# A change to a kernel

A Trainium2 kernel in raw Bass. Each change is traced through the code before it is run; then its result is given, and at the end why.

## The inputs

From the reference program:

~~~python
D_MODEL = 2048
BATCH = 1
SEQ = 512
DEPTH = 1
MIX_W = D_MODEL
ATT_W = MIX_W // 2
HEAD_DIM = 128
N_ATT_HEADS = ATT_W // HEAD_DIM
CONV_W = MIX_W // 4
CONV_TAPS = 3
POOL_W = MIX_W - ATT_W - CONV_W
POOL_WINDOWS = (2, 4, 8, 16)
POOL_GROUP = POOL_W // len(POOL_WINDOWS)
Q_BLOCK = 128
LN_EPS = 1e-5
DEEPNORM_ALPHA = (2 * DEPTH) ** 0.25
DEEPNORM_BETA = (8 * DEPTH) ** -0.25
IN_WIDTHS = (ATT_W, ATT_W, ATT_W, ATT_W, N_ATT_HEADS,
             CONV_W, CONV_W, CONV_W, CONV_W, POOL_W, POOL_W)
IN_W = sum(IN_WIDTHS)
IN_SPLITS = tuple(sum(IN_WIDTHS[:i + 1]) for i in range(len(IN_WIDTHS) - 1))
CHUNK = 64
D_MIX = D_MODEL
ATTN_WIDTH = D_MIX // 2
SSD_WIDTH = D_MIX - ATTN_WIDTH
ATTN_HEAD_DIM = 128
ATTN_Q_HEADS = ATTN_WIDTH // ATTN_HEAD_DIM
ATTN_KV_HEADS = 2
ROPE_THETA = 500000.0
ROPE_PARTIAL_DIV = 4
IDX_HEADS = 16
IDX_HEAD_DIM = 64
IDX_TOPK_MAX = 256
SSD_HEAD_DIM = 64
SSD_HEADS = SSD_WIDTH // SSD_HEAD_DIM
SSD_GROUPS = 4
SSD_STATE = 128
SSD_CONV = 4
def setup_inputs(seed=0):
    out = dict(first_inputs(seed))
    for name, value in second_inputs(seed + 1).items():
        if name != "x":
            out[name + "_2"] = value
    return out
def setup_inputs(seed=0):
    import zlib
    import numpy as np
    out = dict(_drawn_inputs(seed))
    spreads = {}
    factors = {'pool_scale': 4.027, 'conv_b_2': 8.0, 'd_skip_2': 2.692, 'ln_b_2': 5.569}
    for name, (base, spread) in spreads.items():
        noise = np.random.default_rng([zlib.crc32(name.encode()), seed]).standard_normal(out[name].shape)
        drawn = base * np.exp(spread * noise) if base else spread * noise
        out[name] = __import__('jax').numpy.asarray(drawn.astype(out[name].dtype))
    for name, factor in factors.items():
        out[name] = (out[name] * factor).astype(out[name].dtype)
    return out
~~~

## The kernel

This version passes the check below. Parts that the changes do not touch are left out, as marked.

~~~python
from contextlib import ExitStack, contextmanager
import concourse.bass as bass
from concourse import mybir
import numpy as np
P = 128
S = 512
D = 2048
QB = S // P
KT = D // P
UNIT = 1024
UK = UNIT // P
HEADS = 8
# ... lines 13 to 24 left out
T_POOL = T_CONV + 4 * 4
T_BACK1 = T_POOL + 2 * 4
T_MISC = T_BACK1 + 22
# ... lines 28 to 38 left out
ROW_UNITS = [[2, 3, 4, 6, 5, 7], [2, 3, 4, 6, 7, 5]]
BACK_TILES = 22
# ... lines 41 to 48 stand in the diff
for _name, _n in (("b_f", 1), ("conv_w", 12), ("pool_scale", 4), ("conv_w2", 64), ("conv_b2", 16),
                  ("dt_bias", 1), ("a_log", 1), ("d_skip", 8), ("norm_w", 8), ("inv_count", 16), ("ln1_g", KT), ("ln1_b", KT)):
    PC[_name] = NPAR
    NPAR += _n
class Steps:
    def __init__(self, eng, sem):
        self.eng, self.sem, self.n, self.off = eng, sem, 0, 0
# ... lines 56 to 60 left out
    def loop(self, start, end, per):
# ... lines 62 to 67 left out
        self.n = n0 + per * (end - start)
def at(i, n=1):
# ... lines 70 to 76 stand in the diff
    ACT, ALU, AX = mybir.ActivationFunctionType, mybir.AluOpType, mybir.AxisListType.X
    MULT, ADD, SUB, MIN, MAX = ALU.mult, ALU.add, ALU.subtract, ALU.min, ALU.max
# ... lines 79 to 82 left out
    with ExitStack() as ctx:
        def sb(name, shape, dt=fp32):
            return ctx.enter_context(nc.sbuf_tensor(name, shape, dt))
        def sem(name):
            return ctx.enter_context(nc.semaphore(name))
        planes_hi = sb("planes_hi", [P, KT, S], fp32r)
        planes_lo = sb("planes_lo", [P, KT, S], fp32r)
        feats_at = nc.sbuf_base
        feats = sb("feats", [P, KT, S])
        raw_at = nc.sbuf_base
        raw = sb("raw", [P, 4, UNIT])
        w_hi = sb("w_hi", [P, 4, UNIT], fp32r)
        w_lo = sb("w_lo", [P, 4, UNIT], fp32r)
# ... lines 96 to 104 left out
        gT = sb("gT", [P, S])
        gate = sb("gate", [P, S])
# ... lines 107 to 113 left out
        probsT = sb("probsT", [P, QB, S])
# ... lines 115 to 142 left out
                   nc.alloc_sbuf_tensor_at("late_hi1", [P, UNIT], fp32r, offset=vN_at)]
        late_lo = [[nc.alloc_sbuf_tensor_at(f"late_lo{blk}{i}", [P, UNIT], fp32r, offset=a + i * 4 * UNIT)
# ... lines 145 to 150 stand in the diff
        q_lo = nc.alloc_sbuf_tensor_at("q_lo", [P, S], fp32r, offset=spare + 4 * S)
# ... lines 152 to 164 left out
        q2_hi = nc.alloc_sbuf_tensor_at("q2_hi", [P, S - P], fp32r, offset=gT_at)
        q2_lo = nc.alloc_sbuf_tensor_at("q2_lo", [P, S - P], fp32r, offset=probsT_at + 3 * 4 * S)
        causal = rope_q[:, 1, :]
        cum_rows = rope_q[:, 0, :]
        poolw = probsT[:, 0, :].rearrange("p (g d) -> p g d", g=4)
        gamma = probsT[:, :, :].rearrange("p a b -> p (a b)")
        beta = wide[:, :]
        gamma1 = [kT[:, 0, :], kT[:, 1, :], rope_q[:, 0, :], rope_q[:, 1, :]]
        beta1 = [vN[:, 0, :, :].rearrange("p j n -> p (j n)"), vN[:, 1, :, :].rearrange("p j n -> p (j n)"), qT, vT]
        xdt = wide[:, 0:1024].rearrange("p (c f) -> p c f", c=QB)
        states = wide[:, 1024:2048].rearrange("p (c f) -> p c f", c=QB)
        resid = [bias, probs]
        fg_raw = vN[:, 0, 0, :].rearrange("p (k c) -> p k c", k=KT)
# ... lines 178 to 195 left out
        SQ = [tmp[:, :], probsT[:, 2, :]]
        QI = [probs[:, 0, :], probs[:, 1, :], probs[:, 2, :], probs[:, 3, :], probsT[:, 0, :], probsT[:, 1, :],
              feats[:, 0, :], feats[:, 1, :]]
        RELU = [[vT, qT, gate], [bias[:, 0, :], vN[:, 0, :, :].rearrange("p j n -> p (j n)"), probsT[:, 3, :]]]
        banks = [ctx.enter_context(nc.psum_tensor(f"bank{i}", [P, S], fp32)) for i in range(8)]
# ... lines 201 to 207 stand in the diff
        def relu_of(t, i, half):
            return RELU[half][0 if t < NARROW else i - 1]
        def scores_of(t, i, half):
            return [B[3], O][half] if t <= NARROW else SCORES[half][i - 1]
        raw_loaded = [sem(f"raw_loaded{s}") for s in range(4)]
        hi_ready, lo_ready, unit_used = sem("hi_ready"), sem("lo_ready"), sem("unit_used")
        acc_taken = sem("acc_taken")
# ... lines 215 to 221 left out
        plane_hi, planes_ready = sem("plane_hi"), sem("planes_ready")
# ... lines 223 to 229 left out
        feat_done = sem("feat_done")
        qk_hi, qk_ready, v_high, pT_high = sem("qk_hi"), sem("qk_ready"), sem("v_high"), sem("pT_high")
        k2_high, k2_ready, q2_high, q2_ready = sem("k2_high"), sem("k2_ready"), sem("q2_high"), sem("q2_ready")
# ... lines 233 to 238 stand in the diff
        var_ready, root_ready, rstd_ready = sem("var_ready"), sem("root_ready"), sem("rstd_ready")
# ... lines 240 to 244 left out
        decay_kept, decay_loaded = sem("decay_kept"), [[sem(f"decay_loaded{of}{r}") for r in range(4)] for of in range(2)]
# ... lines 246 to 264 left out
        def _(sp):
# ... lines 266 to 268 left out
            def load_x(c):
                k0, k1 = X_CUTS[c]
                sp.dma_start(feats[:, k0:k1, :], x_t[:, k0:k1, :]).then_inc(x_loaded[c], 16)
            sp.dma_start(raw[:, 2, 0:S], stream[0:1, :, 0:S].rearrange("u p n -> p (u n)")).then_inc(half_loaded, 16)
            load_x(1)
            load_x(2)
            sp.dma_start(raw[:, 2, S:UNIT], stream[0:1, :, S:UNIT].rearrange("u p n -> p (u n)")).then_inc(raw_loaded[2], 16)
# ... lines 276 to 282 left out
            sp.wait_ge(planes_ready, UK + 4)
            load(1, 2)
            load(1, 3)
            def load_next(m, s, made=0):
                sp.wait_ge(lo_ready, 4 * m + s - 7)
                load(m, s, made)
            first_pair = 2 * T_BACK1 - 2
            MADE = SUMS_TO - SUMS_FROM
            def load_pair(u):
                sp.wait_ge(feat_done, HEADS) if u == 0 else sp.wait_ge(sums_stored, 64 * u)
                for src, dst in zip((first_pair, stream.shape[0] - 4, first_pair + 4, first_pair + 8), pair_units):
# ... lines 294 to 304 stand in the diff
                if n == SUMS_FROM:
                    sp.wait_ge(sums_stored, 64 * 4)
                sp.wait_ge(lo_ready, 4 * m + s - 7)
                sp.dma_start(raw[:, s, :], sums_dram[n - SUMS_FROM:n - SUMS_FROM + 1, :, :].rearrange("u p n -> p (u n)"))\
                    .then_inc(raw_loaded[s], 16)
            def load_decay(g, of, bufs):
                for r in range(4):
                    row = SSD_HEADS * of + 4 * g + r
                    sp.dma_start(bufs[r], decay_dram[row:row + 1, :].to_broadcast([P, S])).then_inc(decay_loaded[of][r], 16)
            m0, p0 = tile_at(T_SSD, 6)
            m_misc = tile_at(T_MISC, 0)[0]
# ... lines 316 to 327 left out
            for s in (2, 3):
                sp.wait_ge(lo_ready, end_value(0, s + 2))
# ... lines 330 to 333 left out
            for g in range(GROUPS):
                for u in range(12):
                    if u == 2 * p0:
                        if g:
                            sp.wait_ge(ssd_mm, MM_STEPS * (g - 1) + 9)
                        else:
                            sp.wait_ge(decay_kept, 32)
# ... lines 341 to 347 left out
            sp.wait_ge(rows_stored, STORED[1])
        @block.gpsimd
        def _(pool):
# ... lines 351 to 360 left out
            step(nc.gpsimd.memset(last_row[:, :], 0.0))
# ... lines 362 to 370 stand in the diff
                        low_part(m, s)
            def rope_k(g):
                k, sines = kT[:, g, :], (vT, gT)[g][:, :]
# ... lines 374 to 378 left out
            def end_low_parts(blk):
                for v in LAST_ORDER:
                    s = end_slot(blk, v)
                    pool.wait_ge(hi_ready, end_value(blk, v))
                    if v >= 6:
                        ins = nc.gpsimd.tensor_sub(late_lo[blk][v - 6][:, :], raw[:, s, :], late_hi[v - 6][:, :].bitcast(fp32))
                    else:
# ... lines 386 to 392 stand in the diff
            low_part(m_misc, 2)
            low_part(m_misc, 3)
            m0 = tile_at(T_KV, 2)[0] + 1
            low_parts(m_misc + 1, m0)
# ... lines 397 to 403 left out
        def _(pe):
# ... lines 405 to 409 left out
            def project_first():
                parts = {0: 1, 4: 2, UK: 3}
                for e in range(KT):
# ... lines 413 to 415 left out
                    pe.wait_ge(plane_hi, e + 1)
                    hi, lo = w_hi[:, 2 + u, P * k:P * k + P], w_lo[:, 2 + u, P * k:P * k + P]
# ... lines 418 to 421 left out
                    pe.wait_ge(planes_ready, e + 1)
                    last = mm(ACC[1][:, :], hi, planes_lo[:, e, :], False, e == KT - 1)
                    if e % 4 == 3:
                        if e == 3:
                            pe.wait_ge(fg_loaded, 16)
                        for j in range(4):
                            part = mm(M[32 * j:32 * j + HEADS, :], fg_raw[:, e - 3 + j, :], feats[:, e - 3 + j, :],
                                      e == 3, e == KT - 1)
                            if e == KT - 1:
                                part.then_inc(fg_done, 1)
                last.then_inc(unit_used, 2)
            def project(tile, acc_before, planes_cut=None, after={}):
# ... lines 434 to 436 left out
                for u in range(2):
                    s = 2 * p + u
                    pe.wait_ge(lo_ready, 4 * m + s - 3)
                    for k in range(UK):
# ... lines 441 to 443 left out
                        hi, lo = w_hi[:, s, P * k:P * k + P], w_lo[:, s, P * k:P * k + P]
# ... lines 445 to 451 left out
            def project_half(tile, half, acc_before=None, after_unit={}):
# ... lines 453 to 456 left out
                for u in range(2):
# ... lines 458 to 460 left out
                    for k in range(UK):
# ... lines 462 to 464 left out
                        hi, lo = w_hi[:, s, P * k:P * k + P], w_lo[:, s, P * k:P * k + P]
# ... lines 466 to 527 left out
            for h in range(1, HEADS):
                a = h - 1
                first = T_HEAD1 + 4 * h
# ... lines 531 to 549 left out
            def pool_window(g):
                pe.wait_ge(pool_in, 4 - g)
                mm(O[:, :], poolw[:, g, :], tmp[:, :]).then_inc(pool_done, 1)
# ... lines 553 to 557 left out
            def back_products(blk, db, n, s, k, r, end):
                e, rows, o = BACK_ORDER[blk][n], slice(P * r, P * r + P), BACK_SETS[blk][db % 2][r][:, :]
                if db == 3 and n >= 12:
                    hi, lo = late_hi[n // 2 - 6][:, S * k:S * k + S], late_lo[blk][n // 2 - 6][:, S * k:S * k + S]
                else:
                    hi, lo = w_hi[:, s, S * k:S * k + S], w_lo[:, s, S * k:S * k + S]
                mm(o, planes_hi[:, e, rows], hi, n == 0, False)
                mm(o, planes_hi[:, e, rows], lo, False, False)
# ... lines 566 to 593 stand in the diff
                                    rows = slice(P * i + (2 * P if of == "A22" else 0), P * i + (2 * P if of == "A22" else 0) + P)
# ... lines 595 to 601 stand in the diff
                                last = mm(dst[i][:, :], a_lo, hi, False, end, not fresh)
# ... lines 603 to 605 left out
            def project_back(blk, first, after_unit, after_row_block):
                if blk == 0:
# ... lines 608 to 614 stand in the diff
                            s = 2 * p + u
                            pe.wait_ge(lo_ready, 4 * m + s - 3)
                            for k in range(2):
                                n = 4 * q + 2 * u + k
                                if db == 0:
                                    pe.wait_ge(planes_ready, (16 if blk == 0 else 48) + n + 1)
                                for r in range(QB):
                                    last = back_products(blk, db, n, s, k, r, n == KT - 1)
                            last.then_inc(unit_used, 1)
                            if db == 0 and 2 * q + u in after_unit:
                                after_unit[2 * q + u]()
                for r in range(QB):
                    for v in ROW_UNITS[blk]:
                        m, p = tile_at(first, BLOCK3[blk] + v // 2)
                        s = 2 * p + v % 2
                        if r == 0:
                            pe.wait_ge(lo_ready, end_value(blk, v) if v >= 4 else 4 * m + s - 3)
                        for k in range(2):
                            last = back_products(blk, 3, 2 * v + k, s, k, r, v == ROW_UNITS[blk][-1] and k == 1)
                        if r == QB - 1:
                            last.then_inc(unit_used, 1)
                        elif v == ROW_UNITS[blk][-1]:
                            last.then_inc(rows_summed, 1)
                        if (r, v) in after_row_block:
                            after_row_block[r, v]()
            def turn_rows(r, blocks=range(4)):
                pe.wait_ge(rows_scaled, r + 1)
                pe.wait_ge(rest_scaled, r + 1)
                if r == 0:
                    pe.wait_ge(rows_taken, 12)
                for b in blocks:
                    if r == 1:
                        pe.wait_ge(rows_taken, 14) if b < 2 else pe.wait_ge(planes_ready, 32 + b - 1)
                    if r == 2:
                        pe.wait_ge(rows_taken, 15)
                        pe.wait_ge(planes_ready, 32 + (4 if b < 3 else 4 + 3))
                    if r == 3:
                        if b < 2:
                            pe.wait_ge(rows_taken, 16)
                        pe.wait_ge(planes_ready, 32 + (8 if b < 2 else 8 + b - 1))
# ... lines 655 to 661 stand in the diff
            project_half(tile_at(T_MISC, 0), 0, T_MISC - SK - 1)
# ... lines 663 to 674 left out
            def spread_decay():
                pe.wait_ge(prep_ready, 1)
                mm(O[:, 0:64], last_row[:, :], ecumN[:, :, :].rearrange("p c h -> p (c h)")).then_inc(decay_spread, 1)
            def idx_scores(t, i):
# ... lines 679 to 688 left out
                for half in range(2):
                    lanes = slice(64 * half, 64 * half + 64)
                    bank = scores_of(t, i, half)
                    if t == NARROW + 1 and bank is M:
                        pe.wait_ge(ssd_exp, EXP_STEPS * (GROUPS - 1) + 5)
                    mm(bank[:, 0:n], QI[t][lanes, P * i:n], k_idx[lanes, 0:n]).then_inc(idx_scored, 1)
# ... lines 695 to 780 left out
            def attn_start2(g, h_ready):
# ... lines 782 to 784 left out
                for i in range(1, QB):
                    n, rows = P * (i + 1), slice(P * (i - 1), P * i)
# ... lines 787 to 802 left out
        def _(act):
            step = Steps(act, act_steps)
            def signal(ins, s, value):
                ins.then_inc(s, 1)
                act.wait_ge(s, value)
# ... lines 808 to 810 left out
            def round_unit(m, s, value=None, used=None):
                act.wait_ge(unit_used, 4 * m + s - 3 if used is None else used)
                act.wait_ge(raw_loaded[s], 16 * m if s < 2 else 16 * (m + 1))
                signal(nc.scalar.activation(w_hi[:, s, :], raw[:, s, :], ACT.Copy), hi_ready,
                       4 * m + s - 3 if value is None else value)
            def round_end(blk):
                for v in LAST_ORDER:
                    t, s, value = (T_BACK1, T_BACK2)[blk] + BLOCK3[blk] + v // 2, end_slot(blk, v), end_value(blk, v)
# ... lines 819 to 822 left out
                    if blk:
                        act.wait_ge(rows_taken, 16 + 8)
                    else:
                        act.wait_ge(unit_used, 2 * (T_BACK1 + BLOCK2[0]))
# ... lines 827 to 846 left out
            def load_cum_row(a):
# ... lines 848 to 857 stand in the diff
            act.dma_start(par[:, :], params).then_inc(par_loaded, 16)
            def round_qk(h, j):
                dst, src = ((q_hi[:, :], qT[:, :]), (k_hi[:, :], kT[:, 0, :]))[j]
                signal(nc.scalar.activation(dst, src, ACT.Copy), qk_hi, 2 * h + j + 1)
# ... lines 862 to 914 left out
            for h in range(1, HEADS):
# ... lines 916 to 928 left out
                act.wait_ge(feat_done, h)
# ... lines 930 to 933 left out
            def conv_tiles(j):
                for k, dst in enumerate((qT[:, :], kT[:, 0, :], vT[:, :], gate[:, :])):
                    t = tile_at(T_CONV, k, j, 4)
                    turn_round(t)
                    if k == 0:
                        act.wait_ge(feat_done, HEADS + j)
                    take(t, dst, T_CONV + 4 * j + k + 1, ACT.Silu if k == 3 else ACT.Copy)
            for k, dst in enumerate((qT[:, :], kT[:, 0, :], vT[:, :], gate[:, :])):
                t = tile_at(T_CONV, k)
                turn_round(t)
                if k == 3:
                    act.wait_ge(feat_done, HEADS)
# ... lines 946 to 948 left out
            act.wait_ge(feat_done, HEADS)
            act.dma_start(poolw, pool_w).then_inc(poolw_loaded, 16)
            with step.loop(1, 4, 0) as j:
                conv_tiles(j)
            for n in range(4):
                t = tile_at(T_POOL, 2 * n)
                turn_round(t)
                act.wait_ge(feat_done, HEADS + 4 + n)
                take_gate(t, T_POOL + 2 * n + 1)
                t = tile_at(T_POOL, 2 * n + 1)
# ... lines 959 to 987 stand in the diff
                        if n == KT - 1:
                            turn_round(tile_at(first, 0))
                            turn_round(tile_at(first, 1))
                            act.wait_ge(feat_done, 16 * (blk + 1))
                        cut_hi(BACK_ORDER[blk][n], 16 + 32 * blk + n + 1)
                        if n in after_cut:
                            after_cut[n]()
                def load_resid(db):
                    act.dma_start(resid[db % 2][:, :, :],
                                  rows_in[:, S * db:S * db + S].rearrange("(m p) d -> p m d", p=P))\
                        .then_inc(resid_loaded[db % 2], 16)
# ... lines 999 to 1021 stand in the diff
                        act.dma_start(gamma1[db][:, :], ln1[0:1, cols].to_broadcast([P, S])).then_inc(ln1_loaded[db], 16)
# ... lines 1023 to 1037 stand in the diff
                load_table(ACT.Sqrt)
                def root(r):
# ... lines 1040 to 1052 left out
                def cut_turned(r, blocks=range(4)):
                    for b in blocks:
                        n, bank = 4 * r + b + 1, TURNED[r][b]
# ... lines 1056 to 1240 left out
        def _(dve):
            V = nc.vector
            step = Steps(dve, dve_steps)
            def signal(ins, s, value):
                ins.then_inc(s, 1)
                dve.wait_ge(s, value)
            def stt(o, a, scalar, b, op0, op1):
                return V.scalar_tensor_tensor(out=o, in0=a, scalar=scalar, in1=b, op0=op0, op1=op1)
            def waited():
                dve.sem_inc(waits_passed, 1)
            def col(name, i=0):
                return par[:, at(PC[name] + i)]
# ... lines 1253 to 1256 left out
            def cut_back(blk, start, end):
                for n in range(start, end):
                    cut_lo(BACK_ORDER[blk][n], 16 + 32 * blk + n + 1)
# ... lines 1260 to 1350 left out
            def conv_mixer(j):
                dve.wait_ge(acc_taken, T_CONV + 4 * j + 4)
# ... lines 1353 to 1368 left out
                sum_pair(j)
# ... lines 1370 to 1396 stand in the diff
                    dst = bufs[lev % 2]
# ... lines 1398 to 1400 left out
                step(stt(tmp[:, :], src[:, 16:16 + S], 1.0 / w, padded[:, 16:16 + S], MULT, SUB))
# ... lines 1402 to 1425 stand in the diff
                    step(V.bn_stats(stats[:, r, db, :], dst))
# ... lines 1427 to 1464 stand in the diff
                    step(V.bn_stats(stats[:, r, db, :], feats[:, 4 * r + db, :]))
# ... lines 1466 to 1471 left out
                def norm_rows(r):
                    for i in range(len(NORM_CUTS[r]) - 1):
                        c0, c1 = NORM_CUTS[r][i], NORM_CUTS[r][i + 1]
                        part = norm_part(r, i)
# ... lines 1476 to 1481 left out
                def row_done(r):
                    if r < QB - 1:
                        dve.wait_ge(rows_summed, (QB - 1) * blk + r + 1)
                    else:
                        dve.wait_ge(unit_used, 2 * (first + BACK_LAST[blk]))
                    take_rows(3, r)
                    signal(V.bn_aggr(mv[:, r, :], stats[:, r, :, :]), var_ready, 4 * blk + r + 1)
                def scale_rest(r):
                    part = half_row(r, 1)
# ... lines 1491 to 1498 left out
                def cut_turned(r, blocks=range(4)):
                    for b in blocks:
                        n = 32 + 4 * r + b + 1
                        dve.wait_ge(plane_hi, n)
# ... lines 1503 to 1581 left out
            for c in range(QB):
                chunk, end = slice(P * c, P * c + P), P * c + P - 1
# ... lines 1584 to 1847 left out
def back_units(w, order):
    w = w.reshape(KT, P, 4, S)[np.asarray(order)]
    return w.reshape(KT // 2, 2, P, 4, S).transpose(3, 0, 2, 1, 4).reshape(32, P, UNIT)
def kernel(**inputs):
# ... lines 1852 to 1860 left out
    for j in range(4):
# ... lines 1862 to 1868 stand in the diff
    xbc_tiles = []
# ... lines 1870 to 1914 left out
~~~

## The check

Each version is built for the chip and then run in the instruction-level simulator with its race detector on. The run must end, and the outputs must be finite and agree with the reference within bounds. A version can fail by a data race, a semaphore race, a deadlock, NaN or inf, wrong values, a read of memory that it has not written, or a refusal by the build. The simulator fills memory that was never written with NaN and refuses most reads of bytes that still belong to an earlier tile. The race detector takes semaphore waits and drains, with what follows from them, as order. Queue order serves between TensorE's matmuls and transposes, except in the row-tile case below; on another engine it does not order a compute instruction's write after an earlier compute instruction's read, whatever the distance. It also counts as data races, when nothing orders them, two engines on one PSUM bank and 32-partition quadrant, reads included; two matmuls from different row tiles of one tiling mode into one bank and quadrant; and two Pool instructions in which different Q7 cores both read or both write the same 16 partitions, the cores being counted from each operand's start partition. A wait on an engine's compute instruction covers its earlier compute instructions. Most reads of SBUF or PSUM bytes last written under another tensor's name are refused, padding included.

## Change 1, to the kernel above

~~~diff
--- before.py
+++ after.py
@@ -41,8 +41,11 @@
 BLOCK2 = [14, 8]
 BLOCK3 = [BLOCK2[0] + 4, BLOCK2[1] + 4]
 BACK_LAST = [BLOCK3[0] + 4, BLOCK3[1] + 4]
-SEVEN = ["A11", "A12", "S2", "S3", "S1", "A22", "S4"]
+SEVEN = ["A11", "A12", "A22", "S2", "S3", "S1", "S4"]
+SPLIT = range(5, 2 * BLOCK2[0], 2)
 SUMS_FROM, SUMS_TO = 8, 24
+SUMS = ["S3", "S2", "S1", "S4"]
+SUMMED = [("S3", 0), ("S3", 1), ("S1", 0), ("S2", 0), ("S1", 1), ("S2", 1), ("S4", 0), ("S4", 1)]
 X_CUTS = [(0, 1), (1, 2)] + [(k, k + 2) for k in range(2, KT, 2)]
 PC = {}
 NPAR = 0
@@ -70,7 +73,8 @@
     return bass.ds(i, n)
 def tile_at(first, n, i=0, per=0):
     return (first + n) // 2 + i * (per // 2), (first + n) % 2
-BACK_ORDER = [list(range(12)) + [14, 15, 12, 13], list(range(4)) + list(range(8, 16)) + list(range(4, 8))]
+WEIGHT_ORDER = list(range(12)) + [15, 14, 13, 12]
+BACK_ORDER = [list(range(KT)), list(range(4)) + list(range(8, 16)) + list(range(4, 8))]
 EARLY = [8, 4]
 def block_kernel(nc, x_t, x_rows, w_fg, stream, params, pool_w, ln1, ln2, rope_idx, rope_qk, out):
     fp32, fp32r = mybir.dt.float32, mybir.dt.float32r
@@ -145,6 +149,8 @@
                     for i in range(2)] for blk, a in ((0, qT_at), (1, raw_at + 2 * 4 * UNIT))]
         sum_hi = [nc.alloc_sbuf_tensor_at(f"sum_hi{i}", [P, UK, S // 2], fp32r, offset=a) for i, a in enumerate((kT_at, wide_at))]
         sum_lo = [nc.alloc_sbuf_tensor_at(f"sum_lo{i}", [P, UK, S // 2], fp32r, offset=a) for i, a in enumerate((qT_at, probsT_at))]
+        SUM_AT = {"S3": (0, slice(0, S // 2), sum_hi[1]), "S2": (UK, slice(S // 2, S), sum_hi[0]),
+                  "S1": (0, slice(S // 2, S), sum_hi[0]), "S4": (UK, slice(0, S // 2), sum_hi[1])}
         pair_units = [t[:, 2 * i:2 * i + 2, :].rearrange("p a b -> p (a b)") for t in (bias, probs) for i in range(2)]
         spare = feats_at + HEADS * 4 * S
         q_hi = nc.alloc_sbuf_tensor_at("q_hi", [P, S], fp32r, offset=spare)
@@ -201,7 +207,7 @@
         ACC, B, O, M = banks[0:2], banks[2:6], banks[6], banks[7]
         SETS = [B, [ACC[1], ACC[0], O, M]]
         BACK_SETS = [SETS, SETS[::-1]]
-        FROM_LEFT, FROM_ALL, LOWER = [B[2], B[3]], [O, M], [B[0], B[1]]
+        BANKS_OF = {"A11": B[2:4], "S3": B[2:4], "A12": B[0:2], "A22": [O, M], "S4": [O, M], "S2": [ACC[1], ACC[0]], "S1": [ACC[1], ACC[0]]}
         TURNED = [B, [ACC[1], ACC[0], B[0], B[1]], [B[2], B[3], O, B[0]], [M, B[1], B[2], B[3]]]
         SCORES = [[B[1], B[2], B[3]], [B[0], O, M]]
         NARROW = 4
@@ -233,6 +239,7 @@
         v_turned, v_ready = sem("v_turned"), sem("v_ready")
         pair_loaded, sums_made, sums_stored = sem("pair_loaded"), sem("sums_made"), sem("sums_stored")
         planes_summed, sum_cut, sums_ready, parts_taken = sem("planes_summed"), sem("sum_cut"), sem("sums_ready"), sem("parts_taken")
+        split_ready = sem("split_ready")
         pool_in, pool_done = sem("pool_in"), sem("pool_done")
         resid_loaded = [sem("resid_loaded0"), sem("resid_loaded1")]
         ln_loaded, rows_taken = sem("ln_loaded"), sem("rows_taken")
@@ -294,11 +301,13 @@
                     sp.dma_start(dst, stream[src + u:src + u + 1, :, :].rearrange("u p n -> p (u n)")).then_inc(pair_loaded, 16)
             def store_sums(u):
                 sp.wait_ge(sums_made, u + 1)
-                for k, src in zip((0, 2, 3, 1), pair_units):
+                for k, src in zip((1, 3, 0, 2), pair_units):
                     sp.dma_start(sums_dram[4 * k + u:4 * k + u + 1, :, :].rearrange("u p n -> p (u n)"), src).then_inc(sums_stored, 16)
             def load_back(tile, u):
                 m, s = tile // 2, 2 * (tile % 2) + u
                 n = 2 * (tile - T_BACK1) + u
+                if n - 4 in SPLIT:
+                    sp.wait_ge(split_ready, SPLIT.index(n - 4) + 1)
                 if not SUMS_FROM <= n < SUMS_TO:
                     load_next(m, s, MADE if n >= SUMS_TO else 0)
                     return
@@ -362,9 +371,9 @@
             select(last_row[:, :], ALU.not_equal, 1.0, -(P - 1), [[0, P]], 1)
             step(nc.gpsimd.memset(padded[:, 0:16], 0.0))
             nc.gpsimd.memset(ones[:, :], 1.0).then_inc(consts, 1)
-            def low_part(m, s):
+            def low_part(m, s, count=1):
                 pool.wait_ge(hi_ready, 4 * m + s - 3)
-                nc.gpsimd.tensor_sub(w_lo[:, s, :], raw[:, s, :], w_hi[:, s, :].bitcast(fp32)).then_inc(lo_ready, 1)
+                nc.gpsimd.tensor_sub(w_lo[:, s, :], raw[:, s, :], w_hi[:, s, :].bitcast(fp32)).then_inc(lo_ready, count)
             def low_parts(start, end):
                 with pool.Fori(start, end) as m:
                     for s in range(4):
@@ -386,7 +395,17 @@
                         ins = nc.gpsimd.tensor_sub(w_lo[:, s, :], raw[:, s, :], w_hi[:, s, :].bitcast(fp32))
                     ins.then_inc(lo_ready, 1)
             m_misc = tile_at(T_MISC, 0)[0]
-            low_parts(1, m_misc - 1)
+            low_parts(1, T_BACK1 // 2)
+            low_part(T_BACK1 // 2, 0)
+            low_part(T_BACK1 // 2, 1)
+            for n in range(2 * BLOCK2[0]):
+                tile = T_BACK1 + n // 2
+                if n not in SPLIT:
+                    low_part(tile // 2, 2 * (tile % 2) + n % 2, 2 if n + 1 in SPLIT else 1)
+            tile = T_BACK1 + BLOCK2[0]
+            low_part(tile // 2, 2)
+            low_part(tile // 2, 3)
+            low_parts(tile // 2 + 1, m_misc - 1)
             low_part(m_misc - 1, 0)
             low_part(m_misc - 1, 1)
             end_low_parts(0)
@@ -566,28 +585,27 @@
                 return mm(o, planes_lo[:, e, rows], hi, False, end)
             def project_seven(first, after_unit):
                 for n, of in enumerate(SEVEN):
+                    if of == "A22":
+                        pe.wait_ge(feat_done, 16)
                     if of == "S2":
-                        pe.wait_ge(feat_done, 16)
-                    if of == "S3":
-                        pe.wait_ge(parts_taken, 4)
-                    if of == "S1":
-                        pe.wait_ge(parts_taken, 6)
-                    if of == "A22":
-                        pe.wait_ge(parts_taken, 8)
-                    if of == "S4":
-                        pe.wait_ge(rows_taken, 4)
-                    dst = {"A11": FROM_LEFT, "S3": FROM_LEFT, "A22": FROM_LEFT, "A12": LOWER}.get(of, FROM_ALL)
-                    fresh = of in ("A11", "A12", "S2")
+                        pe.wait_ge(acc_taken, T_BACK1)
+                    if of in ("S3", "S1", "S4"):
+                        pe.wait_ge(parts_taken, {"S3": 4, "S1": 8, "S4": 6}[of])
+                    dst = BANKS_OF[of]
+                    fresh = of not in ("S3", "S1")
                     for u in range(4):
                         m, p = tile_at(first, 2 * n + u // 2)
                         s = 2 * p + u % 2
-                        pe.wait_ge(lo_ready, 4 * m + s - 3)
+                        if 4 * n + u in SPLIT:
+                            pe.wait_ge(split_ready, SPLIT.index(4 * n + u) + 1)
+                        else:
+                            pe.wait_ge(lo_ready, 4 * m + s - 3)
                         if of[0] == "S" and u % 2 == 0:
-                            pe.wait_ge(sums_ready, 2 * ("S2", "S3", "S1", "S4").index(of) + u // 2 + 1)
+                            pe.wait_ge(sums_ready, 2 * SUMS.index(of) + u // 2 + 1)
                         for k in range(2):
-                            e = BACK_ORDER[0][2 * u + k + (UK if of in ("A12", "A22", "S1", "S4") else 0)]
+                            e = 2 * u + k + (UK if of in ("A12", "A22") else 0)
                             if of in ("A11", "A12"):
-                                pe.wait_ge(planes_ready, 16 + 2 * u + k + (UK if of == "A12" else 0) + 1)
+                                pe.wait_ge(planes_ready, 16 + e + 1)
                             hi, lo = w_hi[:, s, S * k:S * k + S], w_lo[:, s, S * k:S * k + S]
                             for i in range(2):
                                 if of[0] == "A":
@@ -595,7 +613,7 @@
                                     a_hi, a_lo = planes_hi[:, e, rows], planes_lo[:, e, rows]
                                 else:
                                     rows, b = slice(P * i, P * i + P), 0 if of in ("S2", "S1") else 1
-                                    a_hi, a_lo = sum_hi[b][:, e % UK, rows], sum_lo[b][:, e % UK, rows]
+                                    a_hi, a_lo = sum_hi[b][:, e, rows], sum_lo[b][:, e, rows]
                                 end = u == 3 and k == 1
                                 mm(dst[i][:, :], a_hi, hi, fresh and u == 0 and k == 0, False, not fresh)
                                 mm(dst[i][:, :], a_hi, lo, False, False, not fresh)
@@ -608,7 +626,7 @@
                     project_seven(first, after_unit)
                 for db in range(0 if blk else 2, 4):
                     if db >= 2:
-                        pe.wait_ge(rows_taken, 16 * blk + 4 * (db - 1) + (2 if blk == 0 and db == 2 else 0))
+                        pe.wait_ge(rows_taken, 16 * blk + 4 * (db - 1))
                     for q in range(4 if db < 3 else 1):
                         m, p = tile_at(first, BLOCK2[blk] + 4 * (db - 2) + q)
                         for u in range(2):
@@ -655,7 +673,7 @@
                     for k in range(4):
                         last = turn(TURNED[r][b][:, P * k:P * k + P], feats[:, 4 * r + b, P * k:P * k + P])
                     last.then_inc(rows_turned, 1)
-            project_back(0, T_BACK1, {1: lambda: pool_window(0)},
+            project_back(0, T_BACK1, {4: lambda: pool_window(0)},
                          {(1, 6): lambda: turn_rows(0), (2, 6): lambda: turn_rows(1), (3, 5): lambda: turn_rows(2)})
             SK = BACK_TILES
             pe.wait_ge(rows_taken, 14)
@@ -848,10 +866,12 @@
                 act.dma_start(cum_rows, cum_dram[a:a + 1, :].to_broadcast([P, S])).then_inc(cum_loaded, 16)
             def cut_hi(k, value):
                 signal(nc.scalar.activation(planes_hi[:, k, :], feats[:, k, :], ACT.Copy), plane_hi, value)
-            def cut_early(blk, first):
+            def cut_early(blk, first, after_four=None):
                 act.wait_ge(unit_used, 2 * first - 1)
                 act.wait_ge(feat_done, 24 * blk + EARLY[blk])
                 for n in range(EARLY[blk]):
+                    if n == 4 and after_four:
+                        after_four()
                     cut_hi(BACK_ORDER[blk][n], 16 + 32 * blk + n + 1)
             act.dma_start(feats[:, 0:1, :], x_t[:, 0:1, :]).then_inc(x_loaded[0], 16)
             act.dma_start(fg_raw, w_fg).then_inc(fg_loaded, 16)
@@ -959,29 +979,33 @@
                 if n < 3:
                     turn_round(t)
                 else:
-                    round_unit(t[0] + 1, 2 * t[1])
-                    cut_early(0, T_BACK1)
+                    cut_early(0, T_BACK1, lambda: round_unit(t[0] + 1, 2 * t[1]))
                 take(t, padded[:, 16:16 + S], T_POOL + 2 * n + 2)
             def back_and_norm(blk, first, rows_in, after_cut):
                 def round_back(n):
                     m, p = tile_at(first, n // 2)
                     round_unit(m, 2 * p + n % 2)
-                def cut_sum(n, dst, src):
-                    act.wait_ge(planes_summed, ("S1", "S3", "S2", "S4").index(n) + 1)
-                    for h in range(2):
-                        signal(nc.scalar.activation(dst[:, 4 * h:4 * h + 4, :], src[:, 4 * h:4 * h + 4, :], ACT.Copy), sum_cut,
-                               2 * ("S2", "S3", "S1", "S4").index(n) + h + 1)
+                def cut_sum(name, halves=(0, 1)):
+                    k0, rows, dst = SUM_AT[name]
+                    for h in halves:
+                        n = 2 * SUMS.index(name) + h + 1
+                        act.wait_ge(planes_summed, SUMMED.index((name, h)) + 1)
+                        signal(nc.scalar.activation(dst[:, 4 * h:4 * h + 4, :], feats[:, k0 + 4 * h:k0 + 4 * h + 4, rows], ACT.Copy),
+                               sum_cut, n)
                 act.wait_ge(unit_used, 2 * first)
                 if blk == 0:
                     round_back(3)
                     act.wait_ge(feat_done, 15)
-                    for n in range(UK, KT):
-                        if n == 12:
-                            round_back(4)
-                        if n == 14:
-                            round_back(5)
-                            act.wait_ge(feat_done, 16)
-                        cut_hi(BACK_ORDER[0][n], 16 + n + 1)
+                    for n in range(UK, 12):
+                        cut_hi(n, 16 + n + 1)
+                    round_back(4)
+                    for n in range(12, 15):
+                        cut_hi(n, 16 + n + 1)
+                    round_back(5)
+                    cut_sum("S3")
+                    round_back(6)
+                    cut_sum("S2", [0])
+                    round_back(7)
                 else:
                     act.wait_ge(feat_done, 16 * blk + 15)
                     for n in range(EARLY[1], KT):
@@ -999,23 +1023,27 @@
                 if blk:
                     act.wait_ge(rows_stored, STORED[0])
                 else:
-                    round_back(6)
                     act.wait_ge(sums_stored, 64 * 4)
                 load_resid(0)
                 load_resid(1)
                 if blk == 0:
-                    for n in range(7, 2 * BLOCK2[0]):
+                    round_back(8)
+                    act.wait_ge(feat_done, 16)
+                    cut_hi(KT - 1, 16 + KT)
+                    for n in range(9, 2 * BLOCK3[0] + 4):
                         round_back(n)
-                        if n == 8:
-                            cut_sum("S2", sum_hi[0], feats[:, 0:UK, 0:S // 2])
-                        if n == 9:
-                            cut_sum("S3", sum_hi[1], feats[:, 0:UK, S // 2:S])
-                        if n == 15:
-                            cut_sum("S1", sum_hi[0], feats[:, UK:KT, S // 2:S])
+                        if n == 11:
+                            cut_sum("S2", [1])
                         if n == 19:
-                            cut_sum("S4", sum_hi[1], feats[:, UK:KT, 0:S // 2])
-                    act.wait_ge(rows_taken, 6)
-                    load_resid(2)
+                            cut_sum("S1")
+                        if n == 23:
+                            cut_sum("S4")
+                        if n == 2 * BLOCK2[0]:
+                            act.wait_ge(rows_taken, 4)
+                            load_resid(2)
+                        if n == 2 * BLOCK2[0] + 4:
+                            act.wait_ge(rows_taken, 8)
+                            load_resid(3)
                 if blk:
                     for db in range(4):
                         cols = slice(S * db, S * db + S)
@@ -1023,15 +1051,12 @@
                         act.dma_start(beta1[db][:, :], ln1[1:2, cols].to_broadcast([P, S])).then_inc(ln1_loaded[db], 16)
                     act.dma_start(gamma, ln2[0:1, :].to_broadcast([P, D])).then_inc(ln_loaded, 16)
                     act.dma_start(beta, ln2[1:2, :].to_broadcast([P, D])).then_inc(ln_loaded, 16)
-                for db in range(0 if blk else 2, 4):
+                for db in range(0 if blk else 3, 4):
                     if db in (1, 2):
                         act.wait_ge(rows_taken, 16 * blk + 4 * db)
                         load_resid(db + 1)
                     if db == 3:
                         round_end(blk)
-                    elif blk == 0:
-                        for n in range(2 * BLOCK2[0], 2 * BLOCK3[0] + 4):
-                            round_back(n)
                     else:
                         for q in ((2, 3), range(4), range(4))[db]:
                             turn_round(tile_at(first, 4 * db + q))
@@ -1370,27 +1395,42 @@
             bufs = [wide[:, 0:16 + S], wide[:, 16 + S:2 * (16 + S)]]
             for b in bufs:
                 step(V.memset(b[:, 0:16], 0.0))
-            def sum_planes(n, u):
-                a, b = BACK_ORDER[0][2 * u], BACK_ORDER[0][UK + 2 * u]
+            def cut_pairs(start, end):
+                for n in range(start, end, 2):
+                    k = slice(n, n + 2)
+                    dve.wait_ge(plane_hi, 16 + n + 2)
+                    V.tensor_sub(planes_lo[:, k, :], feats[:, k, :], planes_hi[:, k, :].bitcast(fp32)).then_inc(planes_ready, 2)
+                    dve.wait_ge(planes_ready, 16 + n + 2)
+            def sum_planes(name, h):
+                a, b = slice(4 * h, 4 * h + 4), slice(UK + 4 * h, UK + 4 * h + 4)
                 left, right = slice(0, S // 2), slice(S // 2, S)
-                a11, a21 = feats[:, a:a + 2, left], feats[:, a:a + 2, right]
-                a12, a22 = feats[:, b:b + 2, left], feats[:, b:b + 2, right]
-                if n == "S1":
-                    ins = V.tensor_add(a22, a21, a22)
-                elif n == "S3":
-                    ins = V.tensor_sub(a21, a11, a21)
-                elif n == "S2":
-                    ins = V.tensor_sub(a11, a22, a11)
+                a11, a21, a12, a22 = feats[:, a, left], feats[:, a, right], feats[:, b, left], feats[:, b, right]
+                if name == "S3":
+                    ins = V.tensor_sub(a11, a11, a21)
+                elif name == "S1":
+                    ins = V.tensor_add(a21, a21, a22)
+                elif name == "S2":
+                    ins = V.tensor_sub(a22, a22, a11)
                 else:
-                    ins = V.tensor_sub(a12, a12, a11)
-                if u < 3:
-                    step(ins)
-                else:
-                    signal(ins, planes_summed, ("S1", "S3", "S2", "S4").index(n) + 1)
+                    ins = V.tensor_sub(a12, a12, a22)
+                signal(ins, planes_summed, SUMMED.index((name, h)) + 1)
+            def low_sum(name):
+                k0, rows, hi = SUM_AT[name]
+                lo = sum_lo[sum_hi.index(hi)]
+                for h in range(2):
+                    n, k = 2 * SUMS.index(name) + h + 1, slice(4 * h, 4 * h + 4)
+                    dve.wait_ge(sum_cut, n)
+                    signal(V.tensor_sub(lo[:, k, :], feats[:, k0 + 4 * h:k0 + 4 * h + 4, rows], hi[:, k, :].bitcast(fp32)),
+                           sums_ready, n)
+            def split_low(n):
+                tile = T_BACK1 + n // 2
+                s = 2 * (tile % 2) + n % 2
+                dve.wait_ge(hi_ready, 4 * (tile // 2) + s - 3)
+                signal(V.tensor_sub(w_lo[:, s, :], raw[:, s, :], w_hi[:, s, :].bitcast(fp32)), split_ready, SPLIT.index(n) + 1)
             for n, g in enumerate((3, 2, 1, 0)):
                 w = 2 << g
                 if g == 0:
-                    cut_back(0, 0, EARLY[0])
+                    cut_pairs(0, UK)
                 dve.wait_ge(acc_taken, T_POOL + 2 * n + 2)
                 src = padded
                 for lev in range(g + 1):
@@ -1402,24 +1442,24 @@
                 step(V.tensor_mul(tmp[:, 0:w - 1], src[:, 16:16 + w - 1], par[:, PC["inv_count"]:PC["inv_count"] + w - 1]))
                 signal(V.tensor_sub(tmp[:, 0:w - 1], tmp[:, 0:w - 1], padded[:, 16:16 + w - 1]), pool_in, n + 1)
                 if g == 0:
-                    cut_back(0, EARLY[0], KT - 2)
-                    for u in range(3):
-                        sum_planes("S1", u)
+                    cut_pairs(UK, 10)
+                    sum_planes("S3", 0)
+                    cut_pairs(10, 14)
+                    sum_planes("S3", 1)
+                    sum_planes("S1", 0)
+                    sum_planes("S2", 0)
+                    split_low(5)
+                    low_sum("S3")
+                    split_low(7)
                 dve.wait_ge(pool_done, n + 1)
-                signal(stt(feats[:, 12 + g, :], O[:, :], col("pool_scale", g), gate[:, :], MULT, MULT),
+                signal(stt(feats[:, 12 + n, :], O[:, :], col("pool_scale", g), gate[:, :], MULT, MULT),
                        feat_done, 12 + n + 1)
-            cut_back(0, KT - 2, KT)
+            cut_pairs(KT - 2, KT)
             def back_and_norm(blk, first):
-                def low_sum(n):
-                    v, b, src = {"S2": (0, 0, feats[:, 0:UK, 0:S // 2]), "S3": (1, 1, feats[:, 0:UK, S // 2:S]),
-                                 "S1": (2, 0, feats[:, UK:KT, S // 2:S]), "S4": (3, 1, feats[:, UK:KT, 0:S // 2])}[n]
-                    for h in range(2):
-                        k = slice(4 * h, 4 * h + 4)
-                        dve.wait_ge(sum_cut, 2 * v + h + 1)
-                        signal(V.tensor_sub(sum_lo[b][:, k, :], src[:, k, :], sum_hi[b][:, k, :].bitcast(fp32)),
-                               sums_ready, 2 * v + h + 1)
                 def part(db, r, bank, value):
                     signal(stt(resid[db][:, r, :], resid[db][:, r, :], ALPHA, bank[:, :], MULT, ADD), parts_taken, value)
+                def more(db, r, bank, value):
+                    signal(V.tensor_add(resid[db][:, r, :], resid[db][:, r, :], bank[:, :]), parts_taken, value)
                 def whole(db, r, bank, value):
                     dst = feats[:, 4 * r + db, :]
                     signal(V.tensor_add(dst, resid[db][:, r, :], bank[:, :]), rows_taken, value)
@@ -1427,38 +1467,50 @@
                 def take_seven():
                     def done(n):
                         dve.wait_ge(unit_used, 2 * first + 4 * (SEVEN.index(n) + 1))
-                    sum_planes("S1", 3)
-                    for n in ("S3", "S2", "S4"):
-                        for u in range(4):
-                            sum_planes(n, u)
+                    split_low(9)
+                    sum_planes("S1", 1)
+                    sum_planes("S2", 1)
+                    split_low(11)
                     low_sum("S2")
-                    low_sum("S3")
                     finish_resid(0)
                     finish_resid(1)
                     done("A11")
                     for i in range(2):
-                        part(0, i, FROM_LEFT[i], 2 * i + 1)
-                        part(1, i, FROM_LEFT[i], 2 * i + 2)
-                    done("A12")
+                        part(0, i, BANKS_OF["A11"][i], 2 * i + 1)
+                        part(1, i, BANKS_OF["A11"][i], 2 * i + 2)
+                    split_low(13)
+                    done("A22")
                     for i in range(2):
-                        whole(0, i, LOWER[i], i + 1)
+                        part(0, 2 + i, BANKS_OF["A22"][i], 5 + i)
+                    split_low(15)
+                    sum_planes("S4", 0)
+                    sum_planes("S4", 1)
+                    split_low(17)
                     done("S2")
                     for i in range(2):
-                        part(0, 2 + i, FROM_ALL[i], 5 + i)
+                        more(0, 2 + i, BANKS_OF["S2"][i], 7 + i)
+                    split_low(19)
                     low_sum("S1")
+                    for i in range(2):
+                        whole(0, i, BANKS_OF["A12"][i], 1 + i)
+                    split_low(21)
                     done("S3")
                     for i in range(2):
-                        part(1, 2 + i, FROM_LEFT[i], 7 + i)
+                        part(1, 2 + i, BANKS_OF["S3"][i], 9 + i)
+                    split_low(23)
                     low_sum("S4")
+                    for i in range(2):
+                        whole(0, 2 + i, BANKS_OF["S3"][i], 3 + i)
+                    split_low(25)
                     done("S1")
                     for i in range(2):
-                        whole(1, 2 + i, FROM_ALL[i], 3 + i)
-                    done("A22")
+                        more(1, i, BANKS_OF["S1"][i], 11 + i)
                     for i in range(2):
-                        whole(0, 2 + i, FROM_LEFT[i], 5 + i)
+                        whole(1, 2 + i, BANKS_OF["S1"][i], 5 + i)
+                    split_low(27)
                     done("S4")
                     for i in range(2):
-                        whole(1, i, FROM_ALL[i], 7 + i)
+                        whole(1, i, BANKS_OF["S4"][i], 7 + i)
                 def take_rows(db, r):
                     signal(stt(feats[:, 4 * r + db, :], resid[db % 2][:, r, :], ALPHA, BACK_SETS[blk][db % 2][r][:, :],
                                MULT, ADD), rows_taken, 16 * blk + 4 * db + r + 1)
@@ -1862,7 +1914,7 @@
         tiles += [tile_units(w1, span(4104 + 512 * k + P * j)) for k in range(4)]
     for g in (3, 2, 1, 0):
         tiles += [tile_units(w1, span(6152 + 512 * k + P * g)) for k in (1, 0)]
-    back = back_units(a["w_out"][0], BACK_ORDER[0])
+    back = back_units(a["w_out"][0], WEIGHT_ORDER)
     tiles += [back[0:8], back[12:32]]
     q, k, v, z, qi, ki, wi, zs, xs, bm, cm, dt = 0, 1024, 1280, 1536, 2560, 3584, 3648, 3664, 4688, 5712, 6224, 6736
     tiles.append(tile_units(w2, span(ki, 64) + span(dt, 16) + [-1] * 16 + span(wi, 16)))
~~~

### Trace

1. Hunks, in order.
- Constants: `SEVEN` becomes A11, A12, A22, S2, S3, S1, S4; `SPLIT`, `SUMS`, `SUMMED` are new; `BACK_ORDER[0]` becomes the identity and `WEIGHT_ORDER` ends 15, 14, 13, 12.
- `SUM_AT` maps each sum to feats planes, a row half and a `sum_hi` buffer. `BANKS_OF` gives the PSUM banks.
- New semaphore `split_ready`.
- SP: `store_sums` order, and a `split_ready` wait in `load_back`.
- Pool: low parts skip `SPLIT` units and count 2 on the unit before.
- PE: waits and banks in `project_seven`, `rows_taken` wait for db 2, and `pool_window(0)` moves from key 1 to key 4.
- ACT: `cut_early` callback, `cut_sum` by halves and earlier, `load_resid` placement.
- DVE: paired cuts, in-place sums by halves, `low_sum` and `split_low`, some before the last `pool_done` wait; feats index `12 + n`; new `take_seven`.
- Host: `WEIGHT_ORDER`.

2. Plane order. Pool groups run g = 3, 2, 1, 0, with n = 0..3, and `feats[:, 12 + n, :]` is written. Plane 12 holds group 3, the weight block 15; plane 15 holds group 0, block 12. `WEIGHT_ORDER` ends 15, 14, 13, 12, so they match.

3. Sums in place. S3 = a11 - a21 goes to a11. S1 = a21 + a22 goes to a21. S2 = a22 - a11 uses the new a11, giving a22 - a11 + a21. S4 = a12 - S2. These equal the old four sums, and `SUM_AT` names the same places. The DVE calls run S3/0, S3/1, S1/0, S2/0, then S1/1, S2/1, S4/0, S4/1, which is `SUMMED`. Values 1..8 are met in order.

4. Are the products combined as before? Write P1, P2, N4, P6, P7, P5, P3 for the products of A11, A12, A22, S2, S3, S1, S4.
- B[2:4] holds P1, then P1+P7; ACC holds P6, then P6+P5; O/M holds N4, then fresh P3.
- Rows 2,3 of column 0: N4 + P6 + (P1+P7).
- Rows 2,3 of column 1: (P1+P7) + (P6+P5).
- Rows 0,1 of column 1: P1 + (P6+P5) + P3.
- Rows 0,1 of column 0: P1 + P2.
The old code gives the same four. `fresh = of not in ("S3", "S1")` agrees.

5. Sum weights. The old targets 0, 2, 3, 1 meant S2, S1, A22, S3. Under the new `SEVEN`, dram groups 0..3 are A22, S2, S3, S1, so the targets must be 1, 3, 0, 2, as written.

6. Split units. `SPLIT` is 5, 7, ..., 27, twelve values. DVE calls `split_low` for 5, 7 before the last pool product, then 9, 11, 13, 15, 17, 19, 21, 23, 25, 27. Pool raises `lo_ready` by 2 at unit 4, covering 5. That early count could let SP overwrite raw of unit 5 with unit 9, but `if n - 4 in SPLIT` waits for `split_ready` 1. PE waits for `split_ready` too. Closed.

7. Is there a cycle near the start? With 2T the unit count before the back projection, `round_unit` of unit n waits for `unit_used` 2T+n-3. Unit 7 needs 2T+4, the end of A11, whose planes 0..7 are cut by `cut_pairs(0, UK)`. DVE passes `split_low(7)`, PE reaches unit 4 and `pool_window(0)` with `pool_in` 4 already given, then `pool_done` 4, `feat_done` 16 and plane 15. ACT's `round_back(8)` needs 2T+5, unit 4, which does not need plane 15. `split_low(11)` needs 2T+8; units 5 and 7 are ready by then. No cycle shows.

8. Sum buffers later on. S1 overwrites `sum_hi[0]` after `round_back(19)`, which waits for 2T+16, the end of S2. S4 overwrites `sum_hi[1]` after 2T+20, the end of S3. The low halves follow `done("S2")` and `done("S3")`. The first `sum_hi[1]` write, at `wide_at`, follows `planes_summed` 1, after DVE's window sums have waited. Those close.

9. Bank reuse. S3 waits for `parts_taken` 4, S1 for 8 (its bank's reads give 7 and 8), S4 for 6 (A22's reads give 5 and 6). `feat_done` 16 protects O before A22. db 2 takes B after `rows_taken` 4, past both `whole(0, ...)` pairs. Closed.

10. The first low sum. `low_sum("S3")` now runs on DVE in the g == 0 branch, before `dve.wait_ge(pool_done, n + 1)`. `SUM_AT["S3"]` names `sum_hi[1]`, so `lo = sum_lo[1]`, allocated at `probsT_at`. Its first half writes k 0..3: 4 * 256 * 4 = 4096 bytes from that base. But `poolw = probsT[:, 0, :]` holds the pool weights, loaded once by `act.dma_start(poolw, pool_w)`. The line defining `probsT_at` is left out; `q2_lo` at `probsT_at + 3*4*S` and the 8 KiB size both fit the base of probsT. Row 0 is 2048 bytes, and `poolw[:, 0, :]` is its first 512 bytes. Is the last read of it finished?

11. That read is in `pool_window(0)`: `mm(O[:, :], poolw[:, g, :], tmp[:, :]).then_inc(pool_done, 1)`, now under key 4. The lines calling `after_unit` in `project_seven` are left out; the key must name a unit or a later point than key 1. What does DVE wait for before the write?
- `pool_in` 4 is its own increment, given before the PE read starts.
- `split_low(5)` waits for ACT's rounding of unit 5, which waits for `unit_used` 2T+2, so units 0 and 1.
- `low_sum` half 0 waits for `sum_cut` 1. ACT gives it straight after `round_back(5)` and `planes_summed` 1.
- `split_low(7)`, needing 2T+4, comes after `low_sum` and would still not cover unit 4.
The completion signal is `pool_done`, awaited only afterwards. Units 2 and 3, and with key 4 the matmuls of unit 4 as well, may stand between the last proven PE position and the pool matmul.

12. Could another dependency place the PE read first? On PE, unit 5 waits for `split_ready` 1, which DVE gives before `low_sum`; this orders DVE before PE, not the reverse. `pool_window(0)` waits only for `pool_in`. The Trainium skill's overview says the engines run in parallel unless a semaphore joins them, and that unsynced access to one memory is a real hazard. The old code had every low sum after `pool_done` 4, in `take_seven`, so this conflict is new. Whichever comes first in time, the read and the overwrite are unordered; if the write wins, the pool matmul reads bytes of another tensor.

13. Weighing: the algebra, weight order, split counts and bank waits close. The certain fault is DVE's write of `sum_lo[1]` over `poolw` with nothing after PE's last read of it. It is met at the start of the back projection, before any output. The missing order makes a data race the forecast.

Verdict before the run: it fails with a data race (chance of passing: 10 in 100).

### Result

The version failed with a data race.

~~~text
RaceCondition: Single-core race (core 0)
WRITE(sum_lo1_60) without proper synchronization with prior op READ(probsT) which is PE instruction #3054, but this WRITE is only synchronized with PE instructions through #3017.
Prior Instruction I-3792 :  PE Matmult wait:S[pool_in]>=4 out=[dt.float32@bank6_set:[[512, 128], [1, 512]]] in=[dt.float32@tmp_set:[[512, 128], [1, 512]], dt.float32@probsT_set:[[2048, 128], [1, 128]]] start_tensor_calc=True stop_tensor_calc=True tile_size=(128, 128) tile_position=(0, 0)  update:S[pool_done]++1
Current Instruction I-11213 : DVE TensorTensor wait:S[sum_cut]>=1 out=[dt.float32r@sum_lo1_60_set:[[2048, 128], [1, 1024]]] in=[dt.float32@feats_set:[[8192, 128], [512, 4], [1, 256]], dt.float32@sum_hi1_58_set:[[2048, 128], [1, 1024]]] op=AluOpType.subtract  update:S[sums_ready]++1
~~~

## Trying a fix

Steps 10 and 11 found it: `sum_lo1_60` is `sum_lo[1]` on `probsT`; PE #3054 is the `pool_window(0)` matmul, and #3017 is 37 instructions short. `low_sum("S3")` must follow `pool_done` 4 but precede `low_sum("S2")`, whose `sums_ready` values come next. The start of `take_seven` supplies both.

~~~diff
--- before.py
+++ after.py
@@ -1450,5 +1450,4 @@
                     sum_planes("S2", 0)
                     split_low(5)
-                    low_sum("S3")
                     split_low(7)
                 dve.wait_ge(pool_done, n + 1)
@@ -1468,4 +1467,5 @@
                     def done(n):
                         dve.wait_ge(unit_used, 2 * first + 4 * (SEVEN.index(n) + 1))
+                    low_sum("S3")
                     split_low(9)
                     sum_planes("S1", 1)
~~~

The write now follows `pool_done` 4, the completion of the last `poolw` read. S3 in `feats` stays intact until then, and `sums_ready` still rises from 1 to 8 in order. PE needs these values only at unit 16, and `split_low(7)` keeps its place ahead of the pool wait, so no new cycle shows. The remaining risk is a second fault in the early cuts or left-out lines that this race hid. Chance of passing: 77 in 100.

The patched version passed the check.

The run confirms that the moved call closes the race and that no other fault shows (not run on a chip). It is a cure; S3's low half gives up its start ahead of the pool wait. "PE needs these values only at unit 16" is false: S2's wait at unit 12 for `sums_ready` 3 already needs 1 and 2, which the patch supplies.

## Why change 1 failed

The rule is the check's: only semaphore waits and drains, with what follows from them, order accesses of two engines to the same bytes. Before the change every low sum stood in `take_seven`, after `pool_done` 4. The Trainium skill's overview also calls unsynced access by parallel engines a real hazard. A chip could overwrite the weights before the matmul reads them and give wrong pool features (not run).

The trace in hindsight. The forecast was right. Steps 10 and 11 decided it: the overlap of `poolw` with `sum_lo[1]`, and the proof that DVE's waits reach only units 0 and 1. The message bears both out. Step 1 is false in part where it has `cut_sum` "earlier": that holds for S3 and the first half of S2, but by unit number the second half of S2 moves from 8 to 11, S1 from 15 to 19 and S4 from 19 to 23. The forecast does not rest on it.

Two points rested on left-out lines: that `probsT_at` is the base of `probsT`, and when key 4 calls `pool_window(0)`. The message settles that the sum buffer overlaps the weights, and its distance of 37 fits three units of 12 matmuls and then the pool matmul, so a call after unit 4.

The patched version keeps the plane algebra, the weight order, the split counts and the bank waits that steps 2 to 9 closed, so its pass supports those closures in the simulator. No second fault was named.

To carry over. When a change moves an engine's write ahead of one of its semaphore waits, list every tensor placed over the written bytes and check that each other engine's reads and writes of them, DMAs included, are still ordered against the write by waits or drains, directly or through another engine. Where a wait is to cover an earlier access, count to the exact instruction that it proves finished.
